# Two modulated transformer layers with delta-rule, attention and gated linear mixers

A Trainium2 kernel in Tile, and a series of changes to it. Each change is traced through the code, then its result is given.

The kernel keeps 128 + 256 tokens in `x` with 1024 channels as eight groups of 128 partitions, and runs four `ffn` calls around an `Even` and an `Odd` mixer. Projection weights arrive by DMA in `split_w`, are split into high and low float32r parts, and enter three products that accumulate in PSUM. The modulation vectors in `self.mod` are computed in chunks by the generators `ada` and `ada_rows`, which `ffn` advances with `next(side)` and `next(rows)` so that their DMAs and matmuls fall between its own. In `Even`, `group` refines a block factor `X` together with its transpose `XT` for four heads and applies it to one 128-token block of values. Tile derives the semaphores from reads and writes of tiles and hands out each tag's slots in the order of first writes.

## The inputs

The reference program's inputs, by name, type and shape:

~~~text
x_prompt: float32 [1, 128, 1024]
x_sample: float32 [1, 256, 1024]
state_delta: float32 [1, 1, 2, 4, 128, 128]
cache_k: float32 [1, 1, 128, 2, 128]
cache_v: float32 [1, 1, 128, 2, 128]
state_gla: float32 [1, 1, 2, 4, 128, 256]
c: float32 [1, 1024]
c_ctx: float32 [1024]
norm_g: float32 [2, 3, 1024]
ada_w: float32 [2, 1024, 9216]
ada_b: float32 [2, 9216]
ffn_w_gu: float32 [2, 2, 1024, 5632]
ffn_w_down: float32 [2, 2, 2816, 1024]
even_w_in: float32 [1, 1024, 3088]
even_conv: float32 [1, 5, 1536]
even_a_log: float32 [1, 2, 4]
even_dt_bias: float32 [1, 2, 4]
even_onorm: float32 [1, 128]
even_sink: float32 [1, 4]
even_w_out: float32 [1, 1024, 1024]
odd_w_in: float32 [1, 1024, 3104]
odd_w_gate: float32 [1, 2, 16, 512]
odd_gate_bias: float32 [1, 2, 512]
odd_onorm: float32 [1, 256]
odd_w_out: float32 [1, 1024, 1024]
final_g: float32 [1024]
~~~

## The kernel

This version passes the check below. Parts that the changes do not touch are left out, as marked.

~~~python
from contextlib import ExitStack
from itertools import chain
import concourse.bass as bass
import concourse.tile as tile
from concourse import mybir
from concourse._compat import with_exitstack
F32 = mybir.dt.float32
F32R = mybir.dt.float32r
BF16 = mybir.dt.bfloat16
U32 = mybir.dt.uint32
AF = mybir.ActivationFunctionType
ALU = mybir.AluOpType
AX = mybir.AxisListType
PSUM = bass.MemoryType.PSUM
D = 1024
KD = 8
NP = 128
NS = 256
T = NP + NS
TC = T + 2
NF = 22
EPS = 1e-6
STREAMS = ((0, 0, NP), (1, NP, T))
class Net:
    def __init__(self, ctx, tc, a):
        self.ctx, self.tc, self.nc, self.a = ctx, tc, tc.nc, a
        pool = lambda name, bufs, **kw: ctx.enter_context(tc.tile_pool(name=name, bufs=bufs, **kw))
# ... lines 28 to 39 left out
    def name(self, s):
        self.n += 1
        return f"{s}{self.n}"
    def setup(self):
        nc, a = self.nc, self.a
        self.x = self.keep.tile([128, KD, T], F32, tag="x", name="x")
        self.hh = self.keep.tile([128, KD, TC], F32R, name="hh")
        self.hl = self.keep.tile([128, KD, TC], F32R, name="hl")
        self.mod = self.keep.tile([128, 144, 2], F32, name="mod")
        self.ssum = self.keep.tile([128, T], F32, name="ssum")
        self.rb = self.keep.tile([128, TC], F32, name="rb")
        cond = self.const.tile([128, KD, 2], F32, name="cond")
        nc.sync.dma_start(cond, a["cond"])
        self.cs = self.const.tile([128, KD, 32], F32, name="cs")
        nc.vector.memset(self.cs, 0.0)
        nc.scalar.activation(self.cs[:, :, 0:2], cond, AF.Silu)
        self.pick = self.const.tile([128, 2, 32], F32, name="pick")
        nc.vector.memset(self.pick, 0.0)
        for s in range(2):
            nc.vector.memset(self.pick[:, s, s:s + 1], 1.0)
        self.vec = self.const.tile([128, 7, KD], F32, name="vec")
        nc.sync.dma_start(self.vec, a["vec"])
        self.adab = self.const.tile([128, 144], F32, name="adab")
        nc.sync.dma_start(self.adab, a["adab"])
        self.ident = self.const.tile([128, 128], F32, name="ident")
        nc.sync.dma_start(self.ident, a["ident"])
        self.ones = self.const.tile([128, 128], F32, name="ones")
        nc.vector.memset(self.ones, 1.0)
        nc.vector.memset(self.rb[:, T:TC], 1.0)
    def spill(self):
        self.xd = self.dram.tile([128, KD, T], F32, tag="xd", name=self.name("xd"))
        for k in range(0, KD, 4):
            self.nc.sync.dma_start(self.xd[:, k:k + 4], self.x[:, k:k + 4])
        return self.keep.tile([128, KD * T], F32, tag="x", name=self.name("hold"))
    def unspill(self):
        self.x = self.keep.tile([128, KD, T], F32, tag="x", name=self.name("x"))
        for k in range(0, KD, 2):
            self.nc.sync.dma_start(self.x[:, k:k + 2], self.xd[:, k:k + 2])
    def ada(self, c, pool=None):
        nc = self.nc
        ps = self.pa.tile([128, 512], F32, tag="pa", name=self.name("ada"))
        for k in range(KD):
            for gg in range(2):
                w = (pool or self.adar).tile([128, 1024], F32, tag="aw", name=self.name("aw"))
                nc.sync.dma_start(w, self.a["adaw"][c, k, gg])
                for g in range(2):
                    lo = 64 * gg + 32 * g
                    nc.tensor.matmul(ps[lo:lo + 32], self.cs[:, k, :], w[:, 512 * g:512 * g + 512],
                                     start=k == 0, stop=k == KD - 1)
            if k < KD - 1:
                yield
        self.ada_end(c, ps)
        yield
    def ada_end(self, c, ps):
        nc = self.nc
        sb = self.adar.tile([128, 1024], F32, tag="aw", name=self.name("adasb"))[:, 0:512]
        nc.scalar.copy(sb, ps)
        pt = self.pa.tile([128, 512], F32, tag="pa", name=self.name("adat"))
        for t in range(4):
            nc.tensor.transpose(pt[:, 128 * t:128 * t + 128], sb[:, 128 * t:128 * t + 128], self.ident)
        sl = slice(16 * c, 16 * c + 16)
        nc.vector.tensor_tensor(
            self.mod[:, sl, :].rearrange("p (g t) s -> p g t s", g=4),
            pt.rearrange("p (t g s) -> p g t s", t=4, g=4)[:, :, :, 0:2],
            self.adab[:, sl].rearrange("p (g t) -> p g t", g=4).unsqueeze(3).to_broadcast([128, 4, 4, 2]), op=ALU.add)
    def ada_rows(self, c, pool):
        nc = self.nc
        acc = [pool.tile([128, 2048], F32, tag=f"acc{s}", bufs=1, name=self.name("acc")) for s in range(2)]
        for k in range(KD):
            for gg in range(2):
                w = self.adar.tile([128, 1024], F32, tag="aw", name=self.name("aw"))
                nc.sync.dma_start(w, self.a["adaw"][c, k, gg])
                for s in range(2):
                    t, cs = acc[s][:, 1024 * gg:1024 * gg + 1024], self.cs[:, k, s:s + 1]
                    if k == 0:
                        nc.vector.tensor_scalar(t, w, cs, None, op0=ALU.mult)
                    else:
                        nc.vector.scalar_tensor_tensor(t, w, cs, t, op0=ALU.mult, op1=ALU.add)
                    yield
        ps = self.pa.tile([128, 512], F32, tag="pa", name=self.name("ada"))
        for s in range(2):
            for g in range(4):
                nc.tensor.matmul(ps[32 * g:32 * g + 32], self.pick[:, s], acc[s][:, 512 * g:512 * g + 512],
                                 start=s == 0, stop=s == 1)
        self.ada_end(c, ps)
        yield
    def m(self, l, i):
        i = KD * (9 * l + i)
        return self.mod[:, i:i + KD, :]
    def split_w(self, src, n, to=None):
        nc = self.nc
        w = self.ring.tile([128, 1024], F32, tag="w", bufs=3, name=self.name("w"))
        nc.sync.dma_start(w[:, 0:n], src)
        wh, wl = to or [self.ring.tile([128, 1024], F32R, tag=t, bufs=2, name=self.name(t)) for t in ("wh", "wl")]
        nc.scalar.copy(wh[:, 0:n], w[:, 0:n])
        nc.vector.tensor_tensor(wl[:, 0:n], w[:, 0:n], wh[:, 0:n].bitcast(F32), op=ALU.subtract)
        return wh, wl
    def split(self, hi, lo, src):
        self.nc.scalar.copy(hi, src)
        return self.nc.vector.tensor_tensor(lo, src, hi.bitcast(F32), op=ALU.subtract)
    def products(self, out, w, xh, xl, nk, m, first, last, k0=0):
        wh, wl = w
        for k in range(nk):
            sl = slice(k * m, k * m + m)
            for i, (s, mv) in enumerate(((wl, xh), (wh, xl), (wh, xh))):
                self.nc.tensor.matmul(out, s[:, sl], mv[:, k0 + k], start=first and k == 0 and i == 0,
                                      stop=last and k == nk - 1 and i == 2)
    def proj(self, src, m=128):
        w = src if isinstance(src, tuple) else self.split_w(src, KD * m)
        p = self.acc.tile([128, 512], F32, tag="acc", name=self.name("acc"))
        self.products(p[0:m, 0:TC], w, self.hh, self.hl, KD, m, True, True)
        return p[0:m, 0:TC]
    def scaled(self, p, t=None):
        if t is None:
            t = self.tmp.tile([128, TC], F32, tag="tg", name=self.name("tg"))
        m = p.shape[0]
        self.nc.vector.tensor_tensor(t[0:m], p, self.rb[0:m], op=ALU.mult)
        return t
    def proj_to(self, dst, src):
        t = self.scaled(self.proj(src))
        for s, lo, hi in STREAMS:
            self.nc.scalar.activation(dst[:, lo:hi], t[:, lo:hi], AF.Identity, bias=t[:, T + s:T + s + 1])
    def bank(self, tag="ps"):
        if tag == "pa":
            return self.pa.tile([128, 512], F32, tag="pa", name=self.name("pa"))
        if tag == "acc":
            return self.acc.tile([128, 512], F32, tag="acc", name=self.name("acc"))
        return self.ps.tile([128, 512], F32, tag=tag, name=self.name(tag))
    def out_proj(self, src, mh, ml, gate, after=None, early={}):
        for mm in range(4):
            w = early.get(mm) or self.split_w(src[mm], 1024)
            for i in range(2):
                p = self.bank("acc")
                wi = tuple(t[:, 512 * i:512 * i + 512] for t in w)
                self.products(p[:, 0:T], wi, mh, ml, 4, 128, True, True)
                self.residual(p, 2 * mm + i, gate)
                if after:
                    after(2 * mm + i)
    def begin_norm(self, l, i, shift, scale):
        nc = self.nc
        self.gs = self.small.tile([128, KD, 2], F32, tag="gs", name=self.name("gs"))
        nc.vector.scalar_tensor_tensor(self.gs, self.m(l, scale), 1.0,
                                       self.vec[:, 3 * l + i, :].unsqueeze(2).to_broadcast([128, KD, 2]),
                                       op0=ALU.add, op1=ALU.mult)
        self.split(self.hh[:, :, T:TC], self.hl[:, :, T:TC], self.m(l, shift))
    def norm_tile(self, k, square=True):
        nc = self.nc
        for s, lo, hi in STREAMS:
            nc.scalar.activation(self.hh[:, k, lo:hi], self.x[:, k, lo:hi], AF.Copy, scale=self.gs[:, k, s:s + 1])
        for s, lo, hi in STREAMS:
            nc.vector.scalar_tensor_tensor(self.hl[:, k, lo:hi], self.x[:, k, lo:hi], self.gs[:, k, s:s + 1],
                                           self.hh[:, k, lo:hi].bitcast(F32), op0=ALU.mult, op1=ALU.subtract)
        if square:
            self.square_tile(k)
    def rsqrt(self, v):
        nc = self.nc
        shape = list(v.shape)
        r = self.small.tile(shape, F32, tag="rsq_r", name=self.name("rsq"))
        t = self.small.tile(shape, F32, tag="rsq_t", name=self.name("rsq"))
        nc.scalar.activation(t, v, AF.Sqrt)
        nc.vector.reciprocal(r, t)
        nc.vector.tensor_tensor(t, r, r, op=ALU.mult)
        nc.vector.tensor_tensor(t, t, v, op=ALU.mult)
        nc.vector.tensor_scalar(t, t, -0.5, 1.5, op0=ALU.mult, op1=ALU.add)
        nc.vector.tensor_tensor(r, r, t, op=ALU.mult)
        return r
    def square_tile(self, k):
        nc = self.nc
        if k == 0:
            nc.scalar.activation(self.ssum, self.x[:, k], AF.Square)
            return
        sq = self.tmp.tile([128, T], F32, tag="sq", name=self.name("sq"))
        nc.scalar.activation(sq, self.x[:, k], AF.Square)
        if k < KD - 1:
            nc.vector.tensor_tensor(self.ssum, self.ssum, sq, op=ALU.add)
        else:
            self.sq = sq
    def preload(self, func):
        t = self.small.tile([128, 1], F32, tag="pre", name=self.name("pre"))
        self.nc.scalar.activation(t, self.ones[:, 0:1], func)
    def end_norm(self, last=False):
        nc = self.nc
        p = self.ps.tile([128, 512], F32, tag="ps", name=self.name("ss"))
        for b in range(3):
            for i, q in enumerate((self.ssum, self.sq)):
                nc.tensor.matmul(p[:, b:b + 1], q[:, 128 * b:128 * b + 128], self.ones[:, 0:1], start=i == 0, stop=i == 1)
        v = self.small.tile([128, 3], F32, tag="sv", name=self.name("sv"))
        nc.vector.tensor_scalar(v, p[:, 0:3], 1.0 / D, EPS, op0=ALU.mult, op1=ALU.add)
        rs = self.rsqrt(v)
        dg = self.tmp.tile([128, 3, 128], F32, tag="sq", name=self.name("dg"))
        for b in range(3):
            nc.vector.tensor_scalar(dg[:, b], self.ident, rs[:, b:b + 1], None, op0=ALU.mult)
        p = self.ps.tile([128, 512], F32, tag="ps", name=self.name("rb"))
        nc.tensor.matmul(p[:, 0:T], self.ones, dg, start=True, stop=True)
        if last:
            return p[:, 0:T]
        nc.scalar.copy(self.rb[:, 0:T], p[:, 0:T])
    def residual(self, p, k, gate, y_only=False):
        nc = self.nc
        for s, lo, hi in STREAMS:
            i = nc.vector.scalar_tensor_tensor(self.x[:, k, lo:hi], p[:, lo:hi], gate[:, k, s:s + 1],
                                               self.x[:, k, lo:hi], op0=ALU.mult, op1=ALU.add)
        return i
    def ffn(self, f, l, gate, after, side=iter(()), rows=None, skip=0):
        nc = self.nc
        hg = self.small.tile([128, KD, 2], F32, tag="hg", name=self.name("hg"))
        with self.tc.tile_pool(name=self.name("ffn"), bufs=1) as pool:
            ah = pool.tile([128, NF // 2, T], F32R, name=self.name("ah"))
            al = pool.tile([128, NF // 2, T], F32R, name=self.name("al"))
            work = lambda tag, n: pool.tile([128, n], F32, tag=tag, bufs=2, name=self.name(tag))
            rows = iter(()) if rows is None else chain(range(skip), self.ada_rows(rows, pool))
            for half in range(2):
                for jj in range(NF // 2):
                    j = half * (NF // 2) + jj
                    pg = self.proj(self.a["wgu"][f, 2 * j])
                    tg = self.scaled(pg)
                    sg = work("sg", T)
                    for s, lo, hi in STREAMS:
                        nc.scalar.activation(sg[:, lo:hi], tg[:, lo:hi], AF.Silu, bias=tg[:, T + s:T + s + 1])
                    pu = self.proj(self.a["wgu"][f, 2 * j + 1])
                    tu = self.scaled(pu, work("tu", TC))
                    a32 = work("a32", T)
                    for s, lo, hi in STREAMS:
                        nc.vector.scalar_tensor_tensor(a32[:, lo:hi], tu[:, lo:hi], tu[:, T + s:T + s + 1],
                                                       sg[:, lo:hi], op0=ALU.add, op1=ALU.mult)
                    last = self.split(ah[:, jj], al[:, jj], a32)
                    next(side, None)
                    with self.tc.issue_after(last.ins):
                        for _ in range(2):
                            next(rows, None)
                if half == 0:
                    nc.vector.tensor_scalar(hg, self.m(l, gate), 0.5, None, op0=ALU.mult)
                else:
                    after(None)
                for m in range(KD):
                    p = self.acc.tile([128, 512], F32, tag="acc", name=self.name("acc"))
                    for c0, c1 in ((0, 6), (6, 11)):
                        w = self.split_w(self.a["wdn"][f, half, m, :, c0:c1], (c1 - c0) * 128)
                        self.products(p[:, 0:T], w, ah, al, c1 - c0, 128, c0 == 0, c1 == 11, k0=c0)
                    last = self.residual(p, m, hg)
                    if half == 0:
                        with self.tc.issue_after(last.ins):
                            next(rows, None)
                    next(side, None)
                    if half == 1:
                        after(m)
    def norm_after(self, l, i, shift, scale):
        def f(m):
            if m is None:
                self.begin_norm(l, i, shift, scale)
            else:
                self.norm_tile(m)
                if m == KD - 1:
                    self.end_norm()
        return f
class Even:
    def __init__(self, n, o, late, after):
        self.n, self.o, self.late = n, o, late
        self.nc, self.a = n.nc, n.a
        self.after = after
    def t(self, shape, tag, bufs=1, dt=F32):
        return self.pool.tile(shape, dt, tag=tag, bufs=bufs, name=self.n.name(tag))
    def tl(self, shape, tag, bufs, dt=F32):
        return self.late.tile(shape, dt, tag=tag, bufs=bufs, name=self.n.name(tag))
    def weights(self):
        self.early = {}
        for j, tag, bufs in ((0, "LA", 6), (1, "LA", 6), (2, "LA", 6), (8, "XT", 2), (9, "BR", 2)):
            to = tuple(self.tl([128, 1024], tag, bufs, F32R) for _ in range(2))
            self.early[j] = self.n.split_w(self.a["evw"][j], 1024, to=to)
            yield
    def run(self, side):
        with self.n.tc.tile_pool(name="even", bufs=1) as self.pool:
            self.steps(side)
    def steps(self, side):
# ... lines 314 to 323 left out
        self.attention_inputs(0)
        for j in range(8, 12):
            self.conv(j)
        self.ob = {}
        self.group(0, 0)
        self.group(1, 0)
        self.attention_inputs(1)
# ... lines 331 to 334 left out
        self.attention(1)
        gate = n.m(0, 5)
        n.unspill()
        n.out_proj(a["evo"][1], self.mh, self.ml, gate)
        self.mh = self.t([128, 4, T], "mh2", dt=F32R)
        self.ml = self.t([128, 4, T], "v", dt=F32R)
        n.nc.scalar.activation(self.gate, self.gate, AF.Silu)
        for b in range(3):
            self.merge(b, on[b])
        for _ in side:
            pass
        self.after(None)
        n.out_proj(a["evo"][0], self.mh, self.ml, gate, self.after)
    def load(self):
        n, nc, a = self.n, self.nc, self.a
# ... lines 350 to 368 left out
    def project(self, blocks):
# ... lines 370 to 377 left out
        for j in blocks:
            t = n.scaled(n.proj(self.early.get(j) or a["evw"][j]))
            c = self.qk[:, j // 2, j % 2] if j < 8 else self.v[:, j - 8]
            for s, lo, hi in STREAMS:
                nc.scalar.activation(c[:, lo + 2 + 2 * s:hi + 2 + 2 * s], t[:, lo:hi], AF.Identity,
                                     bias=t[:, T + s:T + s + 1])
            if j < 8:
                self.conv(j)
    def conv(self, j):
        n, nc = self.n, self.nc
        c = self.qk[:, j // 2, j % 2] if j < 8 else self.v[:, j - 8]
        r = n.tmp.tile([128, TC], F32, tag="xg", name=n.name("cv"))
        nc.scalar.activation(r, c[:, 0:TC], AF.Copy, scale=self.convw[:, j, 0:1])
        for i in range(1, 5):
            nc.vector.scalar_tensor_tensor(r, c[:, i:i + TC], self.convw[:, j, i:i + 1], r, op0=ALU.mult, op1=ALU.add)
        nc.scalar.activation(c[:, 0:TC], r, AF.Silu)
    def write_strength(self):
        n, nc, a = self.n, self.nc, self.a
        t = n.scaled(n.proj(a["evba"], 16))
        ba = n.tmp.tile([16, T], F32, tag="sq", name=n.name("ba"))
        for s, lo, hi in STREAMS:
            nc.scalar.activation(ba[:, lo:hi], t[0:16, lo:hi], AF.Identity, bias=t[0:16, T + s:T + s + 1])
        p = n.bank()
        for b in range(3):
            nc.tensor.transpose(p[:, 16 * b:16 * b + 16], ba[:, 128 * b:128 * b + 128], n.ident[0:16, 0:16])
        self.ba = self.t([128, 3, 16], "ban")
        nc.vector.tensor_copy(self.ba, p[:, 0:48].rearrange("p (b c) -> p b c", b=3))
    def scalars(self):
        n, nc = self.n, self.nc
        sc = lambda name: self.t([128, 3, 8], name)
        bc = lambda v: v.unsqueeze(1).to_broadcast([128, 3, 8])
        V = nc.vector
        beta = sc("beta")
# ... lines 411 to 432 left out
        nc.scalar.activation(ea, self.alog, AF.Exp)
        g = self.g = sc("g")
        V.scalar_tensor_tensor(g, p, -1.0, bc(ea), op0=ALU.mult, op1=ALU.mult)
        ps = n.bank()
        for d in range(2):
            nc.tensor.matmul(ps[:, 12 * d:12 * d + 12], self.tri[:, d], g[:, :, 4 * d:4 * d + 4], start=True, stop=True)
        nc.tensor.matmul(ps[:, 24:48], n.ones, g.rearrange("p b c -> p (b c)"), start=True, stop=True)
        gc = self.gc = sc("gc")
        V.tensor_copy(gc.rearrange("p b (d h) -> p d b h", d=2),
                      ps[:, 0:24].rearrange("p (d b h) -> p d b h", d=2, b=3))
        ngc = self.ngc = sc("ngc")
        V.tensor_scalar(ngc, gc, -1.0, None, op0=ALU.mult)
        gt = sc("ge")
        V.tensor_copy(gt, ps[:, 24:48].rearrange("p (b c) -> p b c", b=3))
        egc, self.ekd, self.egt = sc("gx"), sc("gy"), sc("gy2")
        self.egc = egc
        V.tensor_tensor(self.ekd, gt, gc, op=ALU.subtract)
        nc.scalar.activation(self.ekd, self.ekd, AF.Exp)
        nc.scalar.activation(egc, gc, AF.Exp)
        nc.scalar.activation(self.egt, gt, AF.Exp)
        ps = n.bank()
        for h in range(4):
            for z in range(2):
                sq = n.tmp.tile([128, TC], F32, tag="xg", name=n.name("sqk"))
                nc.scalar.activation(sq, self.qk[:, h, z, 0:TC], AF.Square)
                for b in range(3):
                    i = z * 12 + b * 4 + h
                    nc.tensor.matmul(ps[:, i:i + 1], sq[:, self.col(b)], n.ones[:, 0:1], start=True, stop=True)
        r2 = self.t([128, 24], "r2")
        V.tensor_scalar(r2, ps[:, 0:24], EPS, None, op0=ALU.add)
# ... lines 463 to 471 left out
        V.scalar_tensor_tensor(self.nbe, self.br2, -1.0, egc, op0=ALU.mult, op1=ALU.mult)
    def col(self, b):
        lo = (0, 130, 258)[b]
        return slice(lo, lo + 128)
    def prepare(self, b):
        n, nc = self.n, self.nc
        V = nc.vector
# ... lines 479 to 489 left out
        for d in range(2):
# ... lines 491 to 494 left out
            LA = self.tl([128, 2, 4, 128], "LA", 6)
            L, A = self.L[d, b], self.A[d, b] = LA[:, 0], LA[:, 1]
# ... lines 497 to 505 left out
    def solve(self):
        n, nc = self.n, self.nc
        V = nc.vector
        Lc = self.t([128, 2, 12, 16], "asc", bufs=2)
        X = self.X16 = self.t([128, 2, 12, 16], "X16")
        V.tensor_copy(X.rearrange("p d m c -> p (d m) c"), self.cm[:, 4].unsqueeze(1).to_broadcast([128, 24, 16]))
        for d in range(2):
            c32 = n.tmp.tile([128, 12, 32], F32, tag="xg", name=n.name("c32"))
# ... lines 514 to 517 left out
            hi = n.tmp.tile([128, 12, 16], F32, tag="sq", name=n.name("hi"))
# ... lines 519 to 522 left out
        def span(t, k, w):
            lo = k if w == 1 else 0
            return bass.AP(t.tensor, t.offset + lo, [list(t.ap[0]), [192 + 15 - k - lo, 2], [16, 12],
                                                     [0 if w == 1 else 1, k + 1]])
        for k in range(15):
# ... lines 528 to 534 left out
            u = n.tmp.tile([128, 2, 12, 16], F32, tag="sq", name=n.name("u"))
# ... lines 536 to 538 left out
    def group(self, d, b):
        n, nc = self.n, self.nc
        V = nc.vector
        c = self.col(b)
        L, A = self.L[d, b], self.A[d, b]
        bank4 = lambda: n.bank().rearrange("p (h c) -> p h c", h=4)
        four = lambda v: v.unsqueeze(1).to_broadcast([128, 4, 128])
        XX = self.tl([128, 2, 4, 128], "XT", 2)
        X, XT = XX[:, 0], XX[:, 1]
        BR = self.tl([128, 2, 4, 128], "BR", 2)
        B, R = BR[:, 0], BR[:, 1]
# ... lines 550 to 554 left out
        for h in range(4):
            nc.tensor.transpose(p[:, h], X[:, h], n.ident)
        nc.scalar.copy(XT, p)
        for s in range(2):
            p = bank4()
            for h in range(4):
                nc.tensor.matmul(p[:, h], L[:, h], XT[:, h], start=True, stop=True)
            V.tensor_tensor(B, p, four(self.lev[:, d, s]), op=ALU.mult)
            p = bank4()
            for h in range(4):
                nc.tensor.matmul(p[:, h], X[:, h], B[:, h], start=True, stop=True)
            V.tensor_tensor(XT, XT, p, op=ALU.subtract)
            p = bank4()
            for h in range(4):
                nc.tensor.matmul(p[:, h], B[:, h], X[:, h], start=True, stop=True)
            V.tensor_tensor(X, X, p, op=ALU.subtract)
        first, last = slice(0, 64), slice(64, 128)
        if d:
            first, last = last, first
        p = n.bank()[first, 0:256].rearrange("p (h c) -> p h c", h=4)
        for h in range(4):
            nc.tensor.matmul(p[:, h], L[last, h, first], XT[last, h, last], start=True, stop=True)
        nc.scalar.copy(B[first, :, 0:64], p)
        p = n.bank()[first, 0:256].rearrange("p (h c) -> p h c", h=4)
        for h in range(4):
            nc.tensor.matmul(p[:, h], X[first, h, first], B[first, h, 0:64], start=True, stop=True)
        nc.scalar.activation(XT[first, :, last], p, AF.Copy, scale=-1.0)
        p = bank4()
        for h in range(4):
            nc.tensor.transpose(p[:, h], self.v[:, h, c], n.ident)
        for h in range(4):
            nc.scalar.activation(R[:, h], p[:, h], AF.Copy, scale=self.br[:, b, 4 * d + h:4 * d + h + 1])
        S = self.S[:, d]
        if b:
            p = bank4()
            for h in range(4):
                nc.tensor.matmul(p[:, h], self.qk[:, h, 0, c], S[:, h], start=True, stop=True)
            for h in range(4):
                V.scalar_tensor_tensor(R[:, h], p[:, h], self.nbe[:, b, 4 * d + h:4 * d + h + 1], R[:, h],
                                       op0=ALU.mult, op1=ALU.add)
        p = bank4()
        for h in range(4):
            nc.tensor.matmul(p[:, h], XT[:, h], R[:, h], start=True, stop=True)
        W = self.t([128, 4, 128], "W", bufs=2)
        nc.scalar.copy(W, p)
        p = bank4()
        for h in range(4):
# ... lines 602 to 615 left out
        if b == 0 or b == 1 + d:
# ... lines 617 to 623 left out
            for h in range(4):
                nc.tensor.matmul(p[:, h], kd[:, h], W[:, h], start=True, stop=True)
            if b:
                for h in range(4):
                    V.scalar_tensor_tensor(S[:, h], S[:, h], self.egt[:, b, 4 * d + h:4 * d + h + 1], p[:, h],
                                           op0=ALU.mult, op1=ALU.add)
            else:
                so = B
                nc.scalar.copy(so, p)
                nc.sync.dma_start(self.o["sdel"][d], so)
    def normed(self, b):
        n, nc = self.n, self.nc
        o = self.ob[b]
        ss = self.t([128, 4], "oss", bufs=2)
        junk = n.tmp.tile([128, 128], F32, tag="sq", name=n.name("junk"))
        for h in range(4):
            nc.scalar.activation(junk, o[:, h], AF.Square, accum_out=ss[:, h:h + 1])
        nc.vector.scalar_tensor_tensor(ss, ss, 1.0 / 128, self.qeps[:, b], op0=ALU.mult, op1=ALU.add)
        r = n.rsqrt(ss)
        for h in range(4):
            nc.vector.tensor_scalar(o[:, h], o[:, h], r[:, h:h + 1], None, op0=ALU.mult)
        return o
    def attention_inputs(self, g):
        n, nc, a = self.n, self.nc, self.a
        V = nc.vector
        if g == 0:
            self.att = {}
            self.rope = self.t([128, 2, NS], "rope")
            nc.sync.dma_start(self.rope, a["rope"])
            self.perm = self.t([128, 128], "perm")
            nc.sync.dma_start(self.perm, a["perm"])
            self.am = self.t([128, 2, 384], "am", dt=BF16)
            nc.sync.dma_start(self.am, a["am"])
            self.ck = self.t([128, 2, 128], "ck")
            nc.sync.dma_start(self.ck, a["ck"])
            self.cv = self.t([128, 2, 128], "cvv")
            nc.sync.dma_start(self.cv, a["cv"])
            self.nsink = self.t([128, 4], "nsink")
            V.tensor_scalar(self.nsink, self.sink, -1.0, None, op0=ALU.mult)
        hold = self.hold[:, 4 * T * g:4 * T * g + 4 * T]
        kT = hold[:, 0:T]
        n.proj_to(kT, a["evw"][12 + 4 * g])
        nc.sync.dma_start(self.o["ck"][g], kT[:, 0:NP])
        vT = n.tmp.tile([128, T], F32, tag="xg", name=n.name("avT"))
        n.proj_to(vT, a["evw"][13 + 4 * g])
        p = n.bank("acc")
        for b in range(3):
            nc.tensor.transpose(p[:, 128 * b:128 * b + 128], vT[:, 128 * b:128 * b + 128], n.ident)
        vn = hold[:, T:2 * T].rearrange("p (b c) -> p b c", b=3)
        nc.scalar.copy(vn, p[:, 0:T].rearrange("p (b c) -> p b c", b=3))
        nc.sync.dma_start(self.o["cv"][g], vn[:, 0])
        qT = hold[:, 2 * T:4 * T].rearrange("p (i c) -> p i c", i=2)
        for i in range(2):
            n.proj_to(qT[:, i], a["evw"][14 + 4 * g + i])
        kr = kT[:, NP:T]
        qr = self.t([128, 2, NS], "aqr", bufs=2)
        for dst, src in ((kr, kT[:, NP:T]), (qr[:, 0], qT[:, 0, NP:T]), (qr[:, 1], qT[:, 1, NP:T])):
            p = n.bank("acc")
            nc.tensor.matmul(p[:, 0:NS], self.perm, src, start=True, stop=True)
            rs = n.tmp.tile([128, NS], F32, tag="xg", name=n.name("rs"))
            V.tensor_tensor(rs, p[:, 0:NS], self.rope[:, 1], op=ALU.mult)
            nc.vector.tensor_tensor(dst, src, self.rope[:, 0], op=ALU.mult)
            V.tensor_tensor(dst, dst, rs, op=ALU.add)
        self.att[g] = kT, qT, vn, kr, qr
    def attention(self, g):
        n, nc = self.n, self.nc
        V = nc.vector
# ... lines 691 to 695 left out
        for b in range(3):
            tok = slice(128 * b, 128 * b + 128)
            for i in range(2):
# ... lines 699 to 703 left out
                P = self.t([128, 384], "asc", bufs=2)
# ... lines 705 to 725 left out
                PT = self.t([128, 384], "aPT", bufs=2)
# ... lines 727 to 730 left out
    def gates(self):
        n, nc, a = self.n, self.nc, self.a
        self.gate = self.t([128, 4, T], "gate")
        for h in range(4):
            n.proj_to(self.gate[:, h], a["evw"][20 + h])
    def merge(self, b, on):
        n, nc = self.n, self.nc
        p = n.bank().rearrange("p (h c) -> p h c", h=4)
        tok = slice(128 * b, 128 * b + 128)
        for h in range(4):
            nc.tensor.transpose(p[:, h], on[:, h], n.ident)
        m = self.t([128, 4, 128], "W", bufs=2)
        nc.vector.scalar_tensor_tensor(m, p, self.onorm, self.gate[:, :, tok], op0=ALU.mult, op1=ALU.mult)
        n.split(self.mh[:, :, tok], self.ml[:, :, tok], m)
class Odd:
    def __init__(self, n, o, late, after):
        self.n, self.o, self.late = n, o, late
        self.nc, self.a = n.nc, n.a
        self.after = after
    def t(self, shape, tag, bufs=1, dt=F32):
        return self.pool.tile(shape, dt, tag=tag, bufs=bufs, name=self.n.name(tag))
    def tl(self, shape, tag, dt=F32):
        return self.late.tile(shape, dt, tag=tag, bufs=1, name=self.n.name(tag))
    def weights(self):
        self.early = {}
        halves = [t[:, 1024 * i:1024 * i + 1024] for tag, k in (("Q", 2), ("S1", 2), ("vn", 3), ("mhl", 3))
                  for t in [self.tl([128, 1024 * k], tag, F32R)] for i in range(k)]
        for j in range(len(halves) // 2):
            self.early[j] = self.n.split_w(self.a["odw"][j], 1024, to=(halves[2 * j], halves[2 * j + 1]))
            yield
    def run(self, side):
        with self.n.tc.tile_pool(name="odd", bufs=1) as self.pool:
            self.steps(side)
    def steps(self, side):
        n = self.n
        self.load()
# ... lines 767 to 786 left out
        n.out_proj(self.a["odo"][1], self.mh[1], self.ml[1], gate, self.after, early)
    def operands(self, half):
        if half == 0:
            m = self.tl([128, 2, 4, T], "mhl", F32R)
            self.mh, self.ml = [m[:, 0]], [m[:, 1]]
        else:
            self.mh.append(self.t([128, 4, T], "G0", dt=F32R))
            self.ml.append(self.t([128, 4, T], "G1", dt=F32R))
        g = self.gate[half]
        self.nc.scalar.activation(g, g, AF.Silu)
        for b in range(3):
            self.output(half, b)
    def load(self):
        n, nc, a = self.n, self.nc, self.a
        self.tri = self.t([128, 2, 128], "tri")
        nc.sync.dma_start(self.tri, a["tri"])
        self.pair = self.t([128, 6, 32], "pair", dt=U32)
        nc.sync.dma_start(self.pair, a["pair"])
        self.onorm = self.t([128, 2], "onorm")
        nc.sync.dma_start(self.onorm, a["odn"])
        self.S = self.t([128, 2, 4, 256], "S")
        nc.sync.dma_start(self.S, a["sgla"])
    def decays(self):
# ... lines 810 to 824 left out
        for d, b in groups:
# ... lines 826 to 829 left out
            if b == 0:
                E = self.t([128, 3, 512], "D", bufs=2)
# ... lines 832 to 847 left out
    def project(self):
        n, a = self.n, self.a
        self.kq = self.t([128, 2, 4, T], "kq")
        self.k, self.q = self.kq[:, 0], self.kq[:, 1]
        for j in range(8):
            n.proj_to(self.kq[:, j % 2, j // 2], self.early.get(j) or a["odw"][j])
    def scores(self, half):
        n, nc = self.n, self.nc
        V = nc.vector
        if half == 0:
            self.A = self.t([128, 3, 4, 128], "A")
        W = 2 * T
# ... lines 860 to 867 left out
        def diag(ZK, ZQ):
            pv = n.bank()[:, 0:192].rearrange("p (m c) -> p m c", m=6)
            for h in range(2):
                for b in range(3):
                    for z in range(4):
                        lo = T * h + 128 * b + 32 * z
                        nc.tensor.matmul(pv[32 * z:32 * z + 32, 3 * h + b], ZK[:, lo:lo + 32], ZQ[:, lo:lo + 32],
                                         start=True, stop=True)
            return pv
        for li, s in enumerate((64, 32, 16, 8, 4, 2, 1)):
            m = W // (2 * s)
            E = self.t([128, 2, W], "D", bufs=2)
            DK, DQ = E[:, 0], E[:, 1]
# ... lines 881 to 888 left out
            else:
                nc.scalar.activation(DQ, DQ, AF.Exp, scale=1.0 / 16)
                V.tensor_tensor(DQ, DQ, q, op=ALU.mult)
                DK = k
# ... lines 893 to 912 left out
    def values(self, side):
        n, nc, a = self.n, self.nc, self.a
        self.vn = self.tl([128, 3, 1024], "vn")
        for j in range(8):
            vT = n.tmp.tile([128, T], F32, tag="xg", name=n.name("vT"))
            n.proj_to(vT, a["odw"][8 + j])
            p = n.bank("acc")
            for b in range(3):
                nc.tensor.transpose(p[:, 128 * b:128 * b + 128], vT[:, 128 * b:128 * b + 128], n.ident)
            nc.scalar.copy(self.vn[:, :, 128 * j:128 * j + 128], p[:, 0:T].rearrange("p (b c) -> p b c", b=3))
            next(side, None)
    def states(self):
        n, nc = self.n, self.nc
        V = nc.vector
        S = self.S
        self.Q = self.tl([128, 4, 2, 2, 128], "Q")
        for d in range(2):
            Q = self.Q[:, :, d]
# ... lines 931 to 935 left out
        for d, b in ((0, 0), (1, 0), (0, 1), (1, 2)):
            tok = slice(128 * b, 128 * b + 128)
            K = self.t([128, 4, 128], "u", bufs=2)
# ... lines 939 to 945 left out
            KN = self.t([128, 4, 128], "KN", bufs=2)
            nc.scalar.copy(KN, p)
            for hp in range(2):
# ... lines 949 to 957 left out
                else:
                    so = self.t([128, 2, 256], "u", bufs=2)
                    nc.scalar.copy(so, p)
                    nc.sync.dma_start(self.o["sgla"][d, :, 2 * hp:2 * hp + 2], so)
    def gates(self, half, side):
        n, nc, a = self.n, self.nc, self.a
        if half == 0:
            self.gate = [self.t([128, 4, T], tag) for tag in ("gate", "gate1")]
        for j in range(4):
            n.proj_to(self.gate[half][:, j], a["odw"][16 + 4 * half + j])
            next(side, None)
    def output(self, half, b):
        n, nc = self.n, self.nc
        V = nc.vector
# ... lines 972 to 1000 left out
def tile_kernel(ctx: ExitStack, tc: tile.TileContext, a: dict, o: dict, stop=None):
    nc = tc.nc
    n = Net(ctx, tc, a)
    def dump():
        nc.sync.dma_start(o["dbg"], n.x)
# ... lines 1006 to 1010 left out
    with tc.tile_pool(name="start", bufs=14) as start:
# ... lines 1012 to 1017 left out
    if stop == "odd":
        n.begin_norm(1, 1, 3, 4)
        for k in range(KD):
            n.norm_tile(k, square=False)
        with tc.tile_pool(name="odd_late", bufs=1) as late:
            odd = Odd(n, o, late, n.norm_after(1, 2, 6, 7))
            for _ in odd.weights():
                pass
            odd.run(n.ada(8))
        return dump()
    ada = lambda *cs: chain(*(n.ada(c) for c in cs))
    with tc.tile_pool(name="even_late", bufs=1) as late:
        even = Even(n, o, late, n.norm_after(0, 2, 6, 7))
        if stop != "even":
            n.ffn(0, 0, 2, n.norm_after(0, 1, 3, 4), chain(ada(1), even.weights()), 2, 18)
            if stop == "ffn1":
                return dump()
        else:
            for _ in even.weights():
                pass
        even.run(ada(3, 4))
    if stop in ("even", "l0m"):
        return dump()
    n.ffn(1, 0, 8, n.norm_after(1, 0, 0, 1), chain(range(26), ada(6)), rows=5)
    with tc.tile_pool(name="odd_late", bufs=1) as late:
        odd = Odd(n, o, late, n.norm_after(1, 2, 6, 7))
        n.ffn(2, 1, 2, n.norm_after(1, 1, 3, 4), chain(range(6), odd.weights()), 7)
        odd.run(ada(8))
    def final(m):
        if m is None:
            n.preload(AF.Sqrt)
        else:
            n.square_tile(m)
            nc.scalar.activation(n.x[:, m], n.x[:, m], AF.Copy, scale=n.vec[:, 6, m:m + 1])
    n.ffn(3, 1, 8, final)
    rb = n.end_norm(last=True)
    for k in range(0, KD, 2):
        y = n.x[:, k:k + 2]
        nc.vector.tensor_tensor(y, y, rb.unsqueeze(1).to_broadcast([128, 2, T]), op=ALU.mult)
        nc.sync.dma_start(o["y"][:, k:k + 2], y)
def constants():
    import numpy as np
    f32 = np.float32
    a = {}
    p, c = np.meshgrid(np.arange(128), np.arange(128), indexing="ij")
    a["ident"] = np.eye(128, dtype=f32)
    a["tri"] = np.stack([p <= c, p >= c], axis=1).astype(f32)
    bf16 = mybir.dt.np(BF16)
    up = [(p // (2 * s) == c // (2 * s)) & (p // s % 2 == 0) & (c // s % 2 == 1) for s in (16, 32)]
    up = np.stack(up, axis=0)
    a["lev"] = np.stack([up.transpose(1, 0, 2), up.transpose(2, 0, 1)], axis=1).astype(bf16)
    a["bd"] = (p // 16 == c // 16).astype(bf16)
    r16, c16 = p[:, 0:16] % 16, c[:, 0:16]
    low = p[:, 0:16] % 32 < 16
    a["cm"] = np.stack([(c16 < r16) & low, (c16 < r16) & ~low, (c16 > r16) & low, (c16 > r16) & ~low, c16 == r16],
                       axis=1).astype(f32)
    a["row"] = ((p // 16 == c // 16)[:, None, :] & ((p % 16)[:, 0:1, None] == np.arange(16)[None, :, None])).astype(f32)
    am = np.zeros((128, 2, 384), f32)
    am[:, 0, 128:256] = np.where(c <= p, 0, -1e30)
    am[:, 1, 0:128] = np.where(c >= p, 0, -1e30)
    a["am"] = am.astype(bf16)
    j, i = p[:, 0:32] % 32, c[:, 0:32]
    a["pair"] = np.stack([(j // (2 * s) == i // (2 * s)) & (j // s != i // s) for s in (16, 8, 4, 2, 1)]
                         + [j == i], axis=1).astype(np.uint32)
    t = np.arange(NS)
    inv = (f32(10000.0) ** (-np.arange(32, dtype=f32) / f32(32))).astype(f32)
    ch = np.arange(128)
    pos = np.where((ch < 64)[:, None], (t // 64)[None, :], (t % 64)[None, :]).astype(f32)
    ang = (pos * inv[ch % 32][:, None]).astype(f32)
    sign = np.where(ch % 64 < 32, -1, 1).astype(f32)[:, None]
    a["rope"] = np.stack([np.cos(ang), np.sin(ang) * sign], axis=1).astype(f32)
    a["perm"] = (p == (c ^ 32)).astype(f32)
    return a
# ... lines 1091 to 1139 left out
_OUTS = {"y": (128, KD, T), "sdel": (2, 128, 4, 128), "ck": (2, 128, 128), "cv": (2, 128, 128), "sgla": (2, 128, 4, 256)}
def kernel(**inputs):
# ... lines 1142 to 1147 left out
    for name, v in data.items():
        arrays[f"in_{name}_dram"] = _np.ascontiguousarray(v)
        a[name] = nc.dram_tensor(f"in_{name}_dram", v.shape, mybir.dt.from_np(v.dtype), kind="ExternalInput").ap()
    for name, shape in _OUTS.items():
        o[name] = nc.dram_tensor(f"out_{name}_dram", shape, F32, kind="ExternalOutput").ap()
# ... lines 1153 to 1164 left out
~~~

## The check

Each version is built for the chip and then run in the instruction-level simulator with its race detector on. The run must end, and the outputs must be finite and agree with the reference within bounds. A version can fail by a data race (a PSUM bank conflict among them), a semaphore race, a deadlock, NaN or inf, wrong values, a read of memory that it has not written, or a refusal by the build. The simulator fills memory that was never written with NaN and refuses most reads of bytes that still belong to an earlier tile. Tile gives a tile its slot at its first write; tiles of one tag take their slots in the order in which the code first writes them, while other ready work may be reordered; a deadlock over slots is found when the kernel is built.

## Change 1, to the kernel above

~~~diff
--- before.py
+++ after.py
@@ -324,6 +324,7 @@
         self.attention_inputs(0)
         for j in range(8, 12):
             self.conv(j)
+        self.turn_values()
         self.ob = {}
         self.group(0, 0)
         self.group(1, 0)
@@ -391,6 +392,13 @@
         for i in range(1, 5):
             nc.vector.scalar_tensor_tensor(r, c[:, i:i + TC], self.convw[:, j, i:i + 1], r, op0=ALU.mult, op1=ALU.add)
         nc.scalar.activation(c[:, 0:TC], r, AF.Silu)
+    def turn_values(self):
+        n, nc = self.n, self.nc
+        for b in range(3):
+            p = n.bank().rearrange("p (h c) -> p h c", h=4)
+            for h in range(4):
+                nc.tensor.transpose(p[:, h], self.v[:, h, self.col(b)], n.ident)
+            nc.vector.tensor_copy(self.v[:, :, self.col(b)], p)
     def write_strength(self):
         n, nc, a = self.n, self.nc, self.a
         t = n.scaled(n.proj(a["evba"], 16))
@@ -566,8 +574,8 @@
             V.tensor_tensor(XT, XT, p, op=ALU.subtract)
             p = bank4()
             for h in range(4):
-                nc.tensor.matmul(p[:, h], B[:, h], X[:, h], start=True, stop=True)
-            V.tensor_tensor(X, X, p, op=ALU.subtract)
+                nc.tensor.transpose(p[:, h], XT[:, h], n.ident)
+            nc.scalar.copy(X, p)
         first, last = slice(0, 64), slice(64, 128)
         if d:
             first, last = last, first
~~~

The change adds turn_values, which transposes each block of self.v in place before the group calls, and in group replaces the matmul-and-subtract update of X by a transpose of XT copied into X. Two things are to be checked: whether R in group is filled from self.v with tokens on the partitions, and whether the transposed XT equals the updated X at both levels s.

`project` fills `self.v[:, j - 8]` from `n.scaled(n.proj(...))`, which has channels on the partitions and tokens along the free axis; `conv` filters along that free axis. `turn_values` transposes each 128 by 128 block `self.v[:, h, self.col(b)]` and copies it back, so its partitions become tokens. `group` still runs `nc.tensor.transpose(p[:, h], self.v[:, h, c], n.ident)`, which turns the block a second time. `R[:, h]` therefore gets channels on the partitions. For `b` above 0, `R` is added to products of `self.qk[:, h, 0, c]`, whose output partitions are tokens, so tokens are what `R` must hold. Both axes are 128 long, and no shape objects.

On entry `XT` is the transpose of `X`. The update gives XT - X.T B, whose transpose is X - B.T X, the replaced formula. This holds at the first level and so at the second.

The first `group(0, 0)` already forms `W` from `XT[:, h]` and the wrongly oriented `R[:, h]`. The state and `self.o["sdel"]` take `W`, so the values come out wrong.

Verdict: it gives wrong values.

Result: the version gave wrong values.

~~~text
output 0 (1, 128, 1024): relative error 1.161e+00 (under 2e-2 is asked for); farthest at (0, 49, 877): -52.8035774230957 for 49.35417175292969
output 1 (1, 256, 1024): relative error 1.065e+00 (under 2e-2 is asked for); farthest at (0, 63, 415): -34.03533172607422 for 66.23758697509766
output 2 (1, 1, 2, 4, 128, 128): relative error 1.326e+00 (under 2e-2 is asked for); farthest at (0, 0, 0, 3, 14, 16): 0.06672542542219162 for 1.803194522857666
output 3 (1, 1, 128, 2, 128): relative error 6.732e-07 (under 2e-2 is asked for); farthest at (0, 0, 69, 1, 3): -2.6897084712982178 for -2.6897029876708984
output 4 (1, 1, 128, 2, 128): relative error 6.595e-07 (under 2e-2 is asked for); farthest at (0, 0, 72, 1, 5): 2.3173611164093018 for 2.3173558712005615
[cut]
~~~

## Change 2, to the kernel above

~~~diff
--- before.py
+++ after.py
@@ -566,8 +566,8 @@
             V.tensor_tensor(XT, XT, p, op=ALU.subtract)
             p = bank4()
             for h in range(4):
-                nc.tensor.matmul(p[:, h], B[:, h], X[:, h], start=True, stop=True)
-            V.tensor_tensor(X, X, p, op=ALU.subtract)
+                nc.tensor.transpose(p[:, h], XT[:, h], n.ident)
+            nc.scalar.copy(X, p)
         first, last = slice(0, 64), slice(64, 128)
         if d:
             first, last = last, first
~~~

The change replaces, in group, the matmul of B and X and the subtraction from X by a transpose of XT through n.ident and a Scalar copy into X. Two things are to be checked: whether XT, when it is transposed, already holds the update of the current level s, and whether its transpose equals the X that the next level and the later X[first, h, first] matmul need.

Before the loop over `s`, four transposes of `X[:, h]` and `nc.scalar.copy(XT, p)` make `XT` the transpose of `X`. In each level the matmul of `X[:, h]` and `B[:, h]` yields X.T B, and `V.tensor_tensor(XT, XT, p, op=ALU.subtract)` writes XT - X.T B. The new transposes come after that line and read `XT`, so Tile makes them wait for the subtraction. The `XT` that they read is the updated one.

The transpose of XT - X.T B is X - B.T X. The removed matmul computed B.T X from the old `X` and subtracted it, so the two forms differ only in rounding. The four results take 4 × 128 fp32 columns, one bank, and none accumulates. `nc.scalar.copy(X, p)` overwrites `X` only after the matmul that read the old `X`, since `XT` depends on that product.

Thus `X` and `XT` are again a transposed pair when the second level starts. After it, `X[first, h, first]` holds the required block. Each level still takes three banks.

Verdict: it passes the check.

Result: the version passed the check.

## Change 3, to the kernel above

~~~diff
--- before.py
+++ after.py
@@ -1029,7 +1029,7 @@
     with tc.tile_pool(name="even_late", bufs=1) as late:
         even = Even(n, o, late, n.norm_after(0, 2, 6, 7))
         if stop != "even":
-            n.ffn(0, 0, 2, n.norm_after(0, 1, 3, 4), chain(ada(1), even.weights()), 2, 18)
+            n.ffn(0, 0, 2, n.norm_after(0, 1, 3, 4), chain(ada(1, 2), even.weights()))
             if stop == "ffn1":
                 return dump()
         else:
@@ -1038,23 +1038,17 @@
         even.run(ada(3, 4))
     if stop in ("even", "l0m"):
         return dump()
-    n.ffn(1, 0, 8, n.norm_after(1, 0, 0, 1), chain(range(26), ada(6)), rows=5)
+    n.ffn(1, 0, 8, n.norm_after(1, 0, 0, 1), ada(5))
     with tc.tile_pool(name="odd_late", bufs=1) as late:
         odd = Odd(n, o, late, n.norm_after(1, 2, 6, 7))
-        n.ffn(2, 1, 2, n.norm_after(1, 1, 3, 4), chain(range(6), odd.weights()), 7)
+        n.ffn(2, 1, 2, n.norm_after(1, 1, 3, 4), chain(ada(6, 7), odd.weights()))
         odd.run(ada(8))
-    def final(m):
-        if m is None:
-            n.preload(AF.Sqrt)
-        else:
-            n.square_tile(m)
-            nc.scalar.activation(n.x[:, m], n.x[:, m], AF.Copy, scale=n.vec[:, 6, m:m + 1])
-    n.ffn(3, 1, 8, final)
-    rb = n.end_norm(last=True)
-    for k in range(0, KD, 2):
-        y = n.x[:, k:k + 2]
-        nc.vector.tensor_tensor(y, y, rb.unsqueeze(1).to_broadcast([128, 2, T]), op=ALU.mult)
-        nc.sync.dma_start(o["y"][:, k:k + 2], y)
+    n.ffn(3, 1, 8, lambda m: None if m is None else n.square_tile(m))
+    n.end_norm()
+    for k in range(KD):
+        y = n.tmp.tile([128, T], F32, tag="xg", name=n.name("y"))
+        nc.vector.scalar_tensor_tensor(y, n.x[:, k], n.vec[:, 6, k:k + 1], n.rb[:, 0:T], op0=ALU.mult, op1=ALU.mult)
+        nc.sync.dma_start(o["y"][:, k], y)
 def constants():
     import numpy as np
     f32 = np.float32
~~~

The change computes modulation chunks 2, 5 and 7 with ada on the side iterators instead of ada_rows, and writes the final output through end_norm, n.rb and xg tiles. Two things are to be checked: whether each chunk of self.mod is written before the begin_norm or gate that reads it, and whether ssum, sq and n.rb hold the final norm of n.x when y is formed.

`ada(c)` fills vectors 2c and 2c + 1 of `self.mod`, where `m(l, i)` is vector 9l + i. It takes 8 `next(side)` calls, and `ffn` makes 11 + 8 + 11 + 8 = 38. In the first `ffn`, chunk 1 is traced by call 8 and chunk 2 by call 16; `hg` reads vector 2 after call 11, and `begin_norm` reads 3 and 4 after call 30. `even.weights` takes calls 17 to 21, and `Even` reads vector 5 later. In the second, chunk 5 is traced by call 8 and vector 10 is read after call 30; vector 11 is read by `hg` in the third. In the third, chunks 6 and 7 end at call 16; vectors 12 and 13 are read after call 30, and 15 inside `odd.run`. Each `ada` ends before the next begins, so their `pa` tiles never interleave.

In the second half `residual(p, m, hg)` last writes `x[:, m]` before `square_tile(m)`. `ssum` collects tiles 0 to 6, and `sq` keeps tile 7. `end_norm` sums both and copies the 384 reciprocal roots into `self.rb[:, 0:T]`. Tile orders the eight `y` products after that copy.

Verdict: it passes the check.

Result: the version passed the check.
